# A change to a kernel

A Trainium2 kernel in Tile. Each change is traced through the code before it is run; then its result is given, and at the end why.

## The inputs

From the reference program:

~~~python
D_MODEL = 2048
BATCH = 1
SEQ = 512
DEPTH = 1
DEC_BATCH = 8
DEC_SEQ = 8
PAST_LEN = 4096
PAGE_SIZE = 128
LRU_WIDTH = D_MODEL // 2
SC_WIDTH = D_MODEL - LRU_WIDTH
LRU_HEADS = 16
LRU_HEAD_DIM = LRU_WIDTH // LRU_HEADS
LRU_CONV = 4
LRU_C = 8.0
SC_GROUPS = 16
SC_CONV = 3
IN_COLS = 2 * LRU_WIDTH + 3 * SC_WIDTH
PEER_HEADS = 8
N_KEYS = 128
N_EXPERTS = N_KEYS * N_KEYS
PEER_TOPK = 16
QUERY_DIM = 256
HALF_DIM = QUERY_DIM // 2
PEER_BLOCK = 128
EPS = 1e-6
kernel_name = "hymba_rglru_shortconv_peer_adaln_step"
_drawn_inputs = setup_inputs
def setup_inputs(seed: int = 0) -> dict:
    key = jax.random.key(seed)
    ks = jax.random.split(key, 32)
    f32 = jnp.float32
    nrm = lambda k, shape, s: jax.random.normal(k, shape, f32) * s
    d = D_MODEL
    a0 = jax.random.uniform(ks[20], (DEPTH, LRU_WIDTH), f32, 0.9, 0.999)
    sig = a0 ** (1.0 / LRU_C)
    return {
        "x_prompt": nrm(ks[0], (BATCH, SEQ, d), 1.0),
        "x_sample": nrm(ks[1], (DEC_BATCH, DEC_SEQ, d), 1.0),
        "c_prompt": nrm(ks[2], (BATCH, d), 1.0),
        "c_sample": nrm(ks[3], (DEC_BATCH, d), 1.0),
        "state_lru_h": nrm(ks[4], (DEPTH, DEC_BATCH, LRU_WIDTH), 0.5),
        "state_lru_conv": nrm(ks[5], (DEPTH, DEC_BATCH, LRU_CONV - 1, LRU_WIDTH), 1.0),
        "state_sconv": nrm(ks[6], (DEPTH, DEC_BATCH, SC_CONV - 1, SC_WIDTH), 1.0),
        "w_ada": nrm(ks[7], (DEPTH, d, 6 * d), 0.3 * d ** -0.5),
        "b_ada": nrm(ks[8], (DEPTH, 6 * d), 0.01),
        "norm1_g": 1.0 + nrm(ks[9], (DEPTH, d), 0.02),
        "norm2_g": 1.0 + nrm(ks[10], (DEPTH, d), 0.02),
        "w_in": nrm(ks[11], (DEPTH, d, IN_COLS), d ** -0.5),
        "lru_conv_w": nrm(ks[12], (DEPTH, LRU_CONV, LRU_WIDTH), LRU_CONV ** -0.5),
        "lru_conv_b": nrm(ks[13], (DEPTH, LRU_WIDTH), 0.01),
        "lru_wa": nrm(ks[14], (DEPTH, LRU_HEADS, LRU_HEAD_DIM, LRU_HEAD_DIM), LRU_HEAD_DIM ** -0.5),
        "lru_ba": nrm(ks[15], (DEPTH, LRU_WIDTH), 0.01),
        "lru_wx": nrm(ks[16], (DEPTH, LRU_HEADS, LRU_HEAD_DIM, LRU_HEAD_DIM), LRU_HEAD_DIM ** -0.5),
        "lru_bx": nrm(ks[17], (DEPTH, LRU_WIDTH), 0.01),
        "lru_lambda": jnp.log(sig / (1.0 - sig)),
        "sconv_w": nrm(ks[18], (DEPTH, SC_CONV, SC_WIDTH), SC_CONV ** -0.5),
        "gnorm_lru_g": 1.0 + nrm(ks[19], (DEPTH, LRU_WIDTH), 0.02),
        "gnorm_sc_g": 1.0 + nrm(ks[21], (DEPTH, SC_WIDTH), 0.02),
        "w_out": nrm(ks[22], (DEPTH, d, d), d ** -0.5),
        "peer_wq": nrm(ks[23], (DEPTH, d, PEER_HEADS * QUERY_DIM), d ** -0.5),
        "peer_sub_keys": nrm(ks[24], (DEPTH, 2, N_KEYS, HALF_DIM), HALF_DIM ** -0.5),
        "peer_u": nrm(ks[25], (DEPTH, N_EXPERTS, d), d ** -0.5),
        "peer_v": nrm(ks[26], (DEPTH, N_EXPERTS, d), 0.3),
        "final_g": 1.0 + nrm(ks[27], (d,), 0.02),
    }
def setup_inputs(seed=0):
    import zlib
    import numpy as np
    out = dict(_drawn_inputs(seed))
    spreads = {}
    factors = {'norm2_g': 42.897,
     'lru_ba': 30.896,
     'lru_bx': 8.0,
     'gnorm_lru_g': 92.943,
     'gnorm_sc_g': 87.816,
     'final_g': 22.396}
    for name, (base, spread) in spreads.items():
        noise = np.random.default_rng([zlib.crc32(name.encode()), seed]).standard_normal(out[name].shape)
        drawn = base * np.exp(spread * noise) if base else spread * noise
        out[name] = __import__('jax').numpy.asarray(drawn.astype(out[name].dtype))
    for name, factor in factors.items():
        out[name] = (out[name] * factor).astype(out[name].dtype)
    return out
~~~

## The kernel

This version passes the check below. Parts that the changes do not touch are left out, as marked.

~~~python
from contextlib import ExitStack
import concourse.bass as bass
from concourse import mybir
F32 = mybir.dt.float32
F32R = mybir.dt.float32r
I32 = mybir.dt.int32
U32 = mybir.dt.uint32
AF = mybir.ActivationFunctionType
ALU = mybir.AluOpType
AX = mybir.AxisListType
PSUM = bass.MemoryType.PSUM
DRAM = bass.MemoryType.DRAM
D = 2048
KD = 16
NP = 512
NB = 8
NS = 8
T = NP + NB * NS
# ... lines 19 to 21 left out
NCTX = 1 + NB
W = 1024
KW = 8
EPS = 1e-6
NEG = -3.0e38
NA = NP
# ... lines 28 to 31 left out
GROUPS = (8,) * 9 + (4,)
VQ = 4
VC = D // VQ
TC = 32
# ... lines 36 to 38 left out
RB = 5
RV = 7
ENDS = 1
LATE_K = 8
LATE = 1
PIECE = 5.5
BEHIND = 6.0
RATE = (1.0, 1.7)
PIECE_G = 6.3
HEADS_COUNTED = 4
# ... lines 49 to 55 stand in the diff
TK = 16
HD = 8
NPK = HD * TK
KM = 8
C_BADA = 0
C_N1 = 96
C_N2 = 112
C_CW = 128
C_CB = 160
C_BA = 168
# ... lines 66 to 73 left out
def build(ctx, tc, A, O, dbg=None):
    nc = tc.nc
    V, S, PE, G = nc.vector, nc.scalar, nc.tensor, nc.gpsimd
    const = ctx.enter_context(tc.tile_pool(name="const", bufs=1))
# ... lines 78 to 80 left out
    dr = ctx.enter_context(tc.tile_pool(name="dr", bufs=1, space=DRAM))
    def dump(name, ap):
        if dbg is not None and name in dbg:
            nc.sync.dma_start(dbg[name], ap)
    cols = const.tile([128, C_ALL], F32, name="cols")
    nc.sync.dma_start(cols, A["cols"])
# ... lines 87 to 94 left out
    ident = const.tile([128, 128], F32, name="ident")
    V.tensor_scalar(ident, iota, rowi, None, op0=ALU.is_equal)
    def top16_step(i, vals, idx, src):
        a = slice(0, 8) if i < 3 else slice(8, 16)
        if i in (0, 3):
            V.max(vals[:, a], src)
        elif i == 2:
            V.match_replace(src, vals[:, a], src, NEG)
        else:
            V.max_index(idx[:, a], vals[:, a], src)
# ... lines 105 to 116 left out
    def stream_w(src, nm, share=8):
        his, los = zip(*[half_w(src, nm, hf, share) for hf in range(2)])
        return his, los
# ... lines 120 to 122 left out
    def half_w(src, nm, hf, share=8):
        raw = ws.tile([128, 8, 128], F32, name=f"raw_{nm}_{hf}", tag="wraw", bufs=2)
        nc.sync.dma_start(raw, src[hf])
        return split_w(raw, nm, hf, share)
    def split_w(raw, nm, hf, share=8):
# ... lines 128 to 132 left out
    def mm3(outs, his, los, movs, ks=range(KD)):
# ... lines 134 to 150 left out
    x1d = dr.tile([128, KD, T], F32, name="x1d")
    h2d = dr.tile([NA, D], F32, name="h2d")
    mods = {}
    p1 = ExitStack()
    c1 = p1.enter_context(tc.tile_pool(name="c1", bufs=1))
    adap = p1.enter_context(tc.tile_pool(name="adap", bufs=1))
    big = p1.enter_context(tc.tile_pool(name="big", bufs=1))
    wk = p1.enter_context(tc.tile_pool(name="wk", bufs=1))
    p1p = ExitStack()
    pp = p1p.enter_context(tc.tile_pool(name="pp", bufs=2, space=PSUM))
    pst = p1p.enter_context(tc.tile_pool(name="pst", bufs=2, space=PSUM))
    pax = ExitStack()
    pa = pax.enter_context(tc.tile_pool(name="pa", bufs=1, space=PSUM))
    ct = c1.tile([128, KD, NCTX], F32, name="ct")
    nc.sync.dma_start(ct, A["ct"])
    cpad = c1.tile([128, KD, 32], F32, name="cpad")
    V.memset(cpad, 0.0)
    th = cpad[:, :, 0:NCTX]
    S.activation(th, ct, AF.Tanh, scale=0.5)
    V.tensor_scalar(th, th, 0.5, 0.5, op0=ALU.mult, op1=ALU.add)
    V.tensor_mul(th, th, ct)
    pms = {}
    wa_turn, wa_n = [0], [4]
    def wa_tile(shape, nm):
        wa_turn[0] += 1
        return adap.tile(shape, F32, name=nm, tag=f"wa{wa_turn[0] % wa_n[0]}")
    def ada_mm(j, hc, kq, stat=None):
        if kq == 0:
            pms[j, hc] = pa.tile([128, 512], F32, name=f"ada{j}_{hc}", tag="ada")
        acc = pms[j, hc]
        w = wa_tile([128, 4, 512], f"wa{j}_{hc}_{kq}")
        nc.sync.dma_start(w, A["w_ada"][kq * 512:(kq + 1) * 512, j * D + hc * 512:j * D + (hc + 1) * 512].rearrange(
            "(g p) c -> p g c", p=128) if stat is None else A[j][hc, kq])
        n = 32 if stat is None else NG
        for g in range(4):
            o = n * g % 128
            PE.matmul(acc[o:o + n, :], (cpad if stat is None else stat)[:, 4 * kq + g, :], w[:, g, :],
                      start=kq == 0 and n * g < 128, stop=kq == 3 and n * (3 - g) < 128)
        if kq == 3:
            pms[j, hc] = wk.tile([128, 512], F32, name=f"part{j}_{hc}", tag="part", bufs=1)
            with tc.high_priority():
                S.activation(pms[j, hc], acc, AF.Copy)
    def ada_out(j, hc):
        part = pms.pop((j, hc))
# ... lines 195 to 201 stand in the diff
        m = mods[j][:, 4 * hc:4 * hc + 4, :]
        def b(c):
            return col(c + 4 * hc, 4)[:, :, None].to_broadcast([128, 4, NCTX])
        V.tensor_tensor(m, pm, b(C_BADA + j * KD), op=ALU.add)
        if j in (1, 4):
            V.scalar_tensor_tensor(m, m, 1.0, b(C_N1 if j == 1 else C_N2), op0=ALU.add, op1=ALU.mult)
    def square_sum(src, k, st, nm):
        if k == 0:
            st.append(wk.tile([128, T], F32, name=f"sqa_{nm}", tag="R", bufs=1)[:, :NP])
            S.activation(st[0], src, AF.Square)
        else:
            sq = wk.tile([128, T], F32, name=f"sq_{nm}_{k}", tag="sq", bufs=2)[:, :NP]
            S.activation(sq, src, AF.Square)
            (G if k % 2 and k < 7 else V).tensor_add(st[0], st[0], sq)
    TB = [0, 128, 256, 384, T - 128]
    def norm_stats(st, n, nm, nb=QT):
        pc = (pst.tile([128, 512], F32, name=f"pc_{nm}", tag="st") if nb == QT else
              pa.tile([128, len(TB)], F32, name=f"pc_{nm}", tag="pm"))[:, :nb]
        for i, a in enumerate(TB[:nb]):
            PE.matmul(pc[:, i:i + 1], st[0][:, a:a + 128], ones[:, 0:1], start=True, stop=True)
        c = wk.tile([128, 3, len(TB)], F32, name=f"rc_{nm}", tag="rc", bufs=1)
        rstd(c[:, 0, :nb], pc, n, c[:, 1, :nb], c[:, 2, :nb])
        def spread():
            pr = [pst.tile([128, 512], F32, name=f"st_{nm}_{i}", tag="st") for i in range(1 + (nb > QT))]
            for i in range(4):
                PE.matmul(pr[0][:, i * 128:(i + 1) * 128], c[:, 0, i:i + 1].to_broadcast([128, 128]), ident,
# ... lines 228 to 230 left out
            PE.matmul(pr[1][:, :64], c[:, 0, 4:5].to_broadcast([128, 128]), ident[:, 64:], start=True, stop=True)
# ... lines 232 to 235 left out
    def split(hi, lo, src, eng=V):
        S.activation(hi, src, AF.Copy)
        eng.tensor_sub(lo, src, r32(hi))
    def ctx_b(m, k):
        if isinstance(k, slice):
            return m[:, k, 1:NCTX, None].to_broadcast([128, k.stop - k.start, NB, NS])
        return m[:, k, 1:NCTX, None].to_broadcast([128, NB, NS])
# ... lines 243 to 252 left out
    st = [wk.tile([128, T], F32, name="sqa_n1", tag="R", bufs=1)]
    sqb = wk.tile([128, T], F32, name="sqb_n1", tag="sqb", bufs=1)
    for k in range(KD):
        odd = k in (1, 3, 6, 9)
        sq = (st[0] if k == 0 else sqb if k == 1 else
              wk.tile([128, T], F32, name=f"sq_n1_{k}", tag="yg" if odd else "sq", bufs=2))
        S.activation(sq, x[:, k, :], AF.Square)
        if k > 1:
            acc = sqb if odd else st[0]
# ... lines 262 to 267 left out
    LX = 3 + NP
# ... lines 269 to 271 left out
    def early_tile(i, n, q):
        tag, bufs = EARLY[i][1][n], EARLY[i][2]
        return wk.tile([128, LX], F32, name=f"w{i + 1}{tag}{q}", tag=tag, bufs=bufs)[:, :512]
# ... lines 275 to 287 left out
    def first(e, i):
# ... lines 289 to 292 left out
        if e == 0 and i == 2:
            p_early.append(pst.tile([128, 512], F32, name="pp_y0", tag="st"))
# ... lines 295 to 299 left out
    def piece(j, e, h):
        if h == 0:
            pms[j, e] = pa.tile([128, 512], F32, name=f"ada{j}_{e}", tag="ada")
        acc = pms[j, e]
# ... lines 304 to 308 left out
        if h:
            pms[j, e] = wk.tile([128, 512], F32, name=f"part{j}_{e}", tag="part", bufs=1)
            S.activation(pms[j, e][:, :256], acc[:, :256], AF.Copy)
    def piece_out(j, e):
        part = pms.pop((j, e))
        pt = pa.tile([128, 4, 128], F32, name=f"pm{j}_{e}", tag="pm")[:, :2, :]
        for i in range(2):
            PE.transpose(pt[:, i, :], part[:, i * 128:(i + 1) * 128], ident)
        pm = wk.tile([128, 4, NCTX], F32, name=f"pms{j}_{e}", tag="pms", bufs=1)[:, :2, :]
        V.tensor_reduce(pm, pt.rearrange("p s (g n) -> p s n g", g=4)[:, :, :NCTX, :], axis=AX.X, op=ALU.add)
        if e == 0:
            mods[j] = c1.tile([128, KD, NCTX], F32, name=f"mod{j}")
# ... lines 321 to 330 left out
    def modulate2(e):
# ... lines 332 to 334 left out
        for k in (2 * e, 2 * e + 1):
            ms.append(wk.tile([128, T], F32, name=f"m_h_{k}", tag="sq", bufs=2)[:, :NP])
# ... lines 337 to 340 left out
        V.tensor_tensor(s4(m), s4(m), ctx_b(sh, kk), op=ALU.add)
# ... lines 342 to 345 left out
    for e in range(8):
# ... lines 347 to 354 left out
        if e == 0:
# ... lines 356 to 359 left out
            R = spread()
# ... lines 361 to 382 left out
    raw_x2 = [ws.tile([128, 8, 128], F32, name=f"raw_x2_{hf}", tag="wraw", bufs=2) for hf in range(2)]
    for hf in range(2):
        nc.sync.dma_start(raw_x2[hf], A["w_in"][2][hf])
    w_x2 = [split_w(raw_x2[0], "x2", 0)]
    first(6, 2)
    first(7, 0)
    w_x2.append(split_w(raw_x2[1], "x2", 1))
# ... lines 390 to 393 left out
    nc.sync.dma_start(h0, A["st_h"])
    cst = c1.tile([128, KW, NB, 3], F32, name="cst")
    nc.sync.dma_start(cst, A["st_c"])
    sst = c1.tile([128, KW, NB, 2], F32, name="sst")
    nc.sync.dma_start(sst, A["st_s"])
    gw = []
    for n in ("lru_wa", "lru_wx"):
        g = wk.tile([128, KW, 64], F32, name=f"g_{n}")
        nc.sync.dma_start(g, A[n])
        gw.append(g)
    hb = c1.tile([128, 16], F32, name="hb")
    V.tensor_scalar(hb, col(C_BA, 16), 0.5, None, op0=ALU.mult)
# ... lines 406 to 411 left out
    S.activation(t0, t0, AF.Exp, scale=-1.0)
    V.tensor_scalar(t1, t0, 2.0, None, op0=ALU.add)
# ... lines 414 to 417 left out
    for d in (15, 13, 11, 9, 7, 5, 3, 1):
        V.tensor_mul(t2, t2, t1)
        V.tensor_scalar(t2, t2, 1.0 / d, None, op0=ALU.add)
    V.tensor_mul(t2, t2, t0)
    V.tensor_scalar(sp, lam, -1.0, 0.0, op0=ALU.mult, op1=ALU.max)
    V.scalar_tensor_tensor(sp, t2, 2.0, sp, op0=ALU.mult, op1=ALU.add)
    m2sp = c1.tile([128, KW], F32, name="m2sp")
    V.tensor_scalar(m2sp, sp, -2.0, None, op0=ALU.mult)
    s_keys = wk.tile([128, 2, 128], F32, name="s_keys")
# ... lines 427 to 433 stand in the diff
        for f in pend:
            f()
# ... lines 436 to 441 stand in the diff
            if kq == 3:
                pend.append(lambda: out(j, hc))
                return True
        return not units
    def quad(n=0.25):
        credit[0] += pace[0] * n
        while credit[0] >= 1.0:
            credit[0] -= 1.0
            if aux():
                break
        if passes:
            rate[1] += rate[0] * n
            while rate[1] >= 1.0:
                rate[1] -= 1.0
# ... lines 456 to 466 stand in the diff
    LM = NP
    st_h = c1.tile([128, KW, NCTX], F32, name="o_st_h")
    st_c = c1.tile([128, KW, NCTX, 3], F32, name="o_st_c")
    st_s = c1.tile([128, KW, NCTX, 2], F32, name="o_st_s")
    hs = {}
    xcs = {}
    def wt(n, i, b=1):
        return wk.tile([128, LX], F32, name=f"{n}{i}", tag=n, bufs=b)
    def lru_conv(i, p):
        xp = wt("xp", i, 2)
        V.memset(xp[:, 0:3], 0.0)
        S.activation(xp[:, 3:3 + NP], p, AF.Copy)
        V.tensor_copy(st_c[:, i, 0, :], xp[:, NP:NP + 3])
        xc = wt("xc", i, 2)
        cw = lambda k: cols[:, C_CW + k * KW + i:C_CW + k * KW + i + 1]
        V.tensor_scalar(xc[:, :LN], xp[:, 0:LN], cw(0), cols[:, C_CB + i:C_CB + i + 1], op0=ALU.mult, op1=ALU.add)
        for k in range(1, 4):
            V.scalar_tensor_tensor(xc[:, :LN], xp[:, k:k + LN], cw(k), xc[:, :LN], op0=ALU.mult, op1=ALU.add)
        xcs[i] = xc
    gts = {}
    def lru_gate(i, j):
        xc = xcs[i]
        dst, g, hc = (wt("tr", i), gw[0], i) if j == 0 else (wt("ti", i), gw[1], KW + i)
        pg = pst.tile([128, 512], F32, name=f"pg{i}_{hc}", tag="st")
# ... lines 491 to 493 left out
        S.activation(dst[:, :LN], pg, AF.Tanh, scale=0.5, bias=hb[:, hc:hc + 1])
        gts[i, j] = dst
    def lru(i):
        xc = xcs.pop(i)
        tr, ti = gts.pop((i, 0)), gts.pop((i, 1))
        e = wt("e", i)
        a, u = tr, ti
        n = slice(0, LN)
        S.activation(tr[:, n], tr[:, n], AF.Tanh, scale=m2sp[:, i:i + 1], bias=m2sp[:, i:i + 1])
# ... lines 503 to 507 left out
        S.activation(e[:, n], e[:, n], AF.Sqrt, scale=-1.0)
        V.scalar_tensor_tensor(u[:, n], ti[:, n], 1.0, xc[:, n], op0=ALU.add, op1=ALU.mult)
        V.scalar_tensor_tensor(u[:, n], u[:, n], 0.5, e[:, n], op0=ALU.mult, op1=ALU.mult)
        h = wt("hs", i, 2)
        V.tensor_tensor_scan(h[:, n], a[:, n], u[:, n], 0.0, op0=ALU.mult, op1=ALU.add)
        V.tensor_copy(st_h[:, i, 0:1], h[:, NP - 1:NP])
        hs[i] = h
# ... lines 515 to 521 left out
    def sc_c(i, p):
        sc_t[i] = wk.tile([128, T], F32, name=f"scc{i}", tag="yg", bufs=2)[:, :NP]
        S.activation(sc_t[i], p, AF.Copy)
    def sc_x(i, p):
        cx = wt("xp", f"c{i}", 2)
        V.memset(cx[:, 0:2], 0.0)
        V.tensor_mul(cx[:, 2:2 + NP], p, sc_t[i])
        V.tensor_copy(st_s[:, i, 0, :], cx[:, NP:NP + 2])
        cv = wt("xc", f"c{i}", 2)
        w = lambda k: cols[:, C_SW + k * KW + i:C_SW + k * KW + i + 1]
        V.tensor_scalar(cv[:, :LM], cx[:, :LM], w(0), None, op0=ALU.mult)
        for k in range(1, 3):
            V.scalar_tensor_tensor(cv[:, :LM], cx[:, k:k + LM], w(k), cv[:, :LM], op0=ALU.mult, op1=ALU.add)
        sc_t[i] = cv[:, :LM]
    def sc_b(i, p):
        V.tensor_mul(o[:, KW + i, :], p, sc_t[i])
# ... lines 538 to 542 left out
    def turned_s(j, hc):
        part = pms.pop((j, hc))
        pt = pa.tile([128, 4, 128], F32, name=f"pm{j}_{hc}", tag="pm")
# ... lines 546 to 551 left out
    def s_x(g, j, hc):
        pt = turned_s(j, hc)
        ii = slice(4 * g, 4 * g + 4)
        xp = scr(0, 352).rearrange("p (i b w) -> p i b w", i=4, b=NB)
# ... lines 556 to 567 left out
        pg = pst.tile([128, 512], F32, name=f"spg{g}", tag="st")
# ... lines 569 to 579 left out
        S.activation(t, t, AF.Tanh, scale=0.5)
# ... lines 581 to 587 left out
        V.scalar_tensor_tensor(e, tr, 2.0, e, op0=ALU.mult, op1=ALU.mult)
        V.tensor_scalar(r9(a)[:, :, 1:], r8(e), 1.0, None, op0=ALU.add)
        V.scalar_tensor_tensor(e, e, 2.0, e, op0=ALU.add, op1=ALU.mult)
        S.activation(e, e, AF.Sqrt, scale=-1.0)
        V.scalar_tensor_tensor(ti, ti, 1.0, xc, op0=ALU.add, op1=ALU.mult)
# ... lines 593 to 595 left out
        V.tensor_tensor_scan(h, a, u, 0.0, op0=ALU.mult, op1=ALU.add)
# ... lines 597 to 632 left out
        pc = pa.tile([128, 4, 128], F32, name=f"pc_s{n}", tag="pm")[:, 0, :NG * n]
# ... lines 634 to 646 left out
        V.tensor_tensor(s4(t), s4(turned_s(j, hc)), ctx_b(mods[2], kk), op=ALU.mult)
# ... lines 648 to 652 left out
    def s_modulated():
        xs = samp["x"]
        V.tensor_tensor(xs, xs, scr(1152, NG)[:, None, :].to_broadcast([128, KD, NG]), op=ALU.mult)
        V.tensor_tensor(s4(xs), s4(xs), ctx_b(mods[4], slice(0, KD)), op=ALU.mult)
        V.tensor_tensor(s4(xs), s4(xs), ctx_b(mods[3], slice(0, KD)), op=ALU.add)
        samp["q"] = wk.tile([128, KD, NG], F32, name="s_q", tag="so", bufs=1)
        c = adap.tile([128, 2048], F32, name="s_choice", tag="wa3")
        at = [0]
# ... lines 661 to 680 left out
        pc = pst.tile([128, 512], F32, name=f"s_sc{j}", tag="st")
# ... lines 682 to 696 left out
    def s_resolve():
# ... lines 698 to 709 left out
        V.tensor_scalar(u, a, 8.0, 16.0, op0=ALU.mult, op1=ALU.add)
        V.scalar_tensor_tensor(t, a, 16.0, u, op0=ALU.mult, op1=ALU.min)
        V.tensor_scalar(u, a, 2.0, 46.0, op0=ALU.mult, op1=ALU.add)
        V.tensor_tensor(t, t, u, op=ALU.min)
# ... lines 714 to 725 left out
        V.tensor_reduce(sm, t, axis=AX.X, op=ALU.add)
        V.reciprocal(sm, sm)
        V.tensor_tensor(s_gwt.rearrange("p (h k) -> p h k", h=4), t, sm[:, :, None].to_broadcast([128, 4, TK]), op=ALU.mult)
    def s_passes():
        pax.close()
        h = hTx.enter_context(tc.tile_pool(name="s_hT", bufs=1, space=PSUM)).tile([128, D], F32, name="s_hT")
        for k in range(KD):
            for o_ in (0, NG):
                PE.matmul(h[o_:o_ + NG, k * 128:(k + 1) * 128], samp["x"][:, k, :], ident, start=True, stop=True)
        held = {}
        def fetch(j):
# ... lines 737 to 754 stand in the diff
        units.extend((j, hc, kq, lambda: samp[stat], out) for kq in range(4))
    samp["h"] = s_h
    ada(2, 0, 2)
    for f, g, hc in ((s_x, 0, 0), (s_x, 1, 1), (s_y, 0, 2), (s_y, 1, 3), (s_c, 0, 6), (s_s, 0, 8), (s_b, 0, 4), (s_c, 1, 7), (s_s, 1, 9), (s_b, 1, 5)):
        sam("w_in_s", hc, "h", lambda j, hc, f=f, g=g: f(g, j, hc))
    for hc in range(1, 4):
        ada(2, hc)
    for hc in range(4):
        sam("w_out_s", hc, "o", s_out)
    for j in (4, 3):
        for hc in range(4):
            ada(j, hc)
    ada(5, 0)
# ... lines 768 to 778 stand in the diff
    for i in range(KW):
# ... lines 780 to 797 stand in the diff
    st0, st = [], []
    for i in range(KW):
# ... lines 800 to 812 stand in the diff
    for k in range(KW):
        split(hv[0][:, k, :], hv[1][:, k, :], o[:, k, :], G if k % 2 else V)
    def out_half(k, hf, cut=None):
        hi, lo = half_w(A["w_out"][k], f"o{k}", hf)
        ks = range(8 * hf, 8 * hf + 8)
        for part in (ks[:cut], ks[cut:]) if cut else (ks,):
            mm3([p_out[k]], (hi, hi), (lo, lo), movs, part)
            yield
    p_out = [pp.tile([128, 512], F32, name=f"pp_o{k}", tag="pp") for k in range(2)]
    list(out_half(0, 0))
    spread = norm_stats(st, W, "g1")
    rest_o = out_half(1, 0, 5)
    next(rest_o)
    R = spread()
# ... lines 827 to 833 left out
    dump("o", o)
    x1 = big.tile([128, KD, NP], F32, name="x1", tag="big")
    st = []
    g1 = mods[2]
    q_pre = []
    def preload_q():
        for i in range(2):
            raw, hi, lo = (wt(n, f"q0{i}", b)[:, :512] for n, b in (("tr", 1), (("ti", 1), ("xc", 2))[i], (("e", 1), ("xc", 2))[i]))
            nc.sync.dma_start(raw, A["wq"][0][0][:, 4 * i:4 * i + 4, :].rearrange("p k c -> p (k c)"))
# ... lines 843 to 867 stand in the diff
            for w, pick in ((wh, 0), (wh, 1), (wl, 0)):
                PE.matmul(out, w, halves[i][pick](k), start=k == 0 and w is wh and pick == 0, stop=k == KD - 1 and w is wl)
# ... lines 870 to 876 stand in the diff
    xk = wk.tile([128, T], F32, name=f"xk{k}", tag="yg", bufs=2)[:, :NP]
    nc.sync.dma_start(xk, A["xt"][:, k, :NP])
    w_o = lambda k: (his[k // 8][:, k % 8, :], los[k // 8][:, k % 8, :])
    sq = wk.tile([128, T], F32, name="sq_n2_last", tag="sq", bufs=2)[:, :NP]
    rc = wk.tile([128, 3, len(TB)], F32, name="rc_n2", tag="rc", bufs=1)
    idr = wk.tile([128, 512], F32, name="idr", tag="part", bufs=1)[:, :128].bitcast(F32R)
    V.tensor_copy(idr, ident)
    def sums(pc, blocks):
        for i in blocks:
            PE.matmul(pc[:, i:i + 1], st[0][:, TB[i]:TB[i] + 128], ones[:, 0:1], start=True, stop=True)
    def rstd_part(pc, z):
        rstd(rc[:, 0, z], pc[:, z], D, rc[:, 1, z], rc[:, 2, z])
    def spread_part(pr, blocks):
        for j, i in enumerate(blocks):
            PE.matmul(pr[:, j * 128:(j + 1) * 128], rc[:, 0, i:i + 1].to_broadcast([128, 128]), ident, start=True, stop=True)
    span = ((0, HT), (HT, NP))
    held = {}
    def scaled(i, k, R):
        a, b = span[i]
        m = held[i, k] = wt(("hs", "xp")[k // 2 % 2], f"m_h2_{i}_{k}", 2)[:, :b - a]
        V.tensor_mul(m, x1[:, k, a:b], R)
        S.activation(hv[0][:, k, a:b], m, AF.Identity, bias=mods[3][:, k, 0:1])
    def rest(i, k):
        a, b = span[i]
        V.scalar_tensor_tensor(hv[1][:, k, a:b], held.pop((i, k)), mods[3][:, k, 0:1], r32(hv[0][:, k, a:b]), op0=ALU.add, op1=ALU.subtract)
    at = {}
    def mods_to(i, k, R):
        while at.get(i, 0) <= k:
            n = at.setdefault(i, 0)
# ... lines 906 to 909 left out
            at[i] += 1
    part_mm(p[0][:, :HT], 0, w_o, range(KD))
    V.scalar_tensor_tensor(x1[:, k, :HT], p[0][:, :HT], g1[:, k, 0:1], xk[:, :HT], op0=ALU.mult, op1=ALU.add)
    S.activation(sq[:, :HT], x1[:, k, :HT], AF.Square)
# ... lines 914 to 922 left out
    S.activation(w_second[0], raw, AF.Copy)
    V.tensor_sub(w_second[1], raw, r32(w_second[0]))
    RA = wk.tile([128, T], F32, name="RA", tag="yg", bufs=2)[:, :HT]
    S.activation(RA, pr[:, :HT], AF.Copy)
# ... lines 927 to 932 left out
    psum = {}
    class Held:
        def tile(self, shape, dt, name, tag, bufs):
            pool, t = {"u0": (pp, "pp"), "u1": (pp, "pp"), "g": (pst, "st"), "wide": (wide2, "wide")}[tag]
            return pool.tile(shape, dt, name=name, tag=t)
# ... lines 938 to 941 left out
    def pbank(tag, nm, bufs):
        if tag == "u":
            u_turn[0] += 1
            tag, bufs = f"u{u_turn[0] % 2}", 1
        return psum["p"].tile([128, 512], F32, name=nm, tag=tag, bufs=bufs)
# ... lines 947 to 955 left out
    def q_load(j):
        if j < len(parts_q):
            h, p, hf = parts_q[j]
            qraw[j] = ws.tile([128, 8, 128], F32, name=f"raw_q{h}{p}_{hf}", tag="wraw", bufs=2)
            nc.sync.dma_start(qraw[j], A["wq"][2 * h + p][hf])
    def q_conv(j):
        if j < len(parts_q):
            h, p, hf = parts_q[j]
# ... lines 964 to 971 left out
    def turned(i, q, wide=None):
        wide = wide or pair_banks(f"wide{q}_{i}")
        for b in range(2):
            for k in range(4):
                for z in range(2):
                    c0 = (2 * i + b) * 128
# ... lines 978 to 981 left out
    def stored(i, q, wide):
# ... lines 983 to 985 left out
        for b in range(2):
            c0 = (2 * i + b) * 128
# ... lines 988 to 1040 left out
    V.tensor_scalar(iota1, iota, 1.0, None, op0=ALU.add)
# ... lines 1042 to 1055 left out
    V.tensor_scalar(words, words, rowi, pw, op0=ALU.is_le, op1=ALU.mult)
# ... lines 1057 to 1075 left out
    rq = p2q.enter_context(tc.tile_pool(name="rq", bufs=1))
# ... lines 1077 to 1079 left out
    def score(h, z):
        c0 = tiles[z]
# ... lines 1082 to 1123 left out
        V.tensor_scalar(u, a, 8.0, 16.0, op0=ALU.mult, op1=ALU.add)
        V.scalar_tensor_tensor(t, a, 16.0, u, op0=ALU.mult, op1=ALU.min)
        V.tensor_scalar(u, a, 2.0, 46.0, op0=ALU.mult, op1=ALU.add)
        V.tensor_tensor(t, t, u, op=ALU.min)
# ... lines 1128 to 1150 left out
        for _ in gen:
# ... lines 1152 to 1158 left out
    for i, (_, _, c) in enumerate(GT):
# ... lines 1160 to 1163 left out
    row_log, slots_now, held_by = [], [RB], {}
# ... lines 1165 to 1167 left out
    def new_row(nm):
        s_ = free_slot()
        if s_ is None:
            s_ = min(range(slots_now[0]), key=lambda x: held_by[x])
        k = held_by[s_] = len(row_log)
        row_log.append(False)
        return (gp if s_ < RB else pools["vx"]).tile([128, D], F32, name=nm, tag=f"row{s_}", bufs=1), k
# ... lines 1175 to 1179 left out
        row_log[k] = True
# ... lines 1181 to 1185 left out
    b0 = 0
# ... lines 1187 to 1229 left out
    at = {"l": 0, "c": 0}
# ... lines 1231 to 1257 left out
        V.tensor_scalar(low, iota, rowi, None, op0=ALU.is_lt)
# ... lines 1259 to 1291 left out
    clock = {"pe": 0.0, "dve": 4.0}
# ... lines 1293 to 1295 left out
    def weave(steps, n):
        for i, _ in enumerate(steps):
            if i % 2 and cand_left and next(cand_left[0], "end") == "end":
                cand_left.pop(0)
            if i + 1 == n:
                break
    def dve_jobs(until):
        while clock["dve"] <= until:
            if picks:
                h, s_, z = picks.pop(0)
                st_ = choose_steps(h, s_, z)
                weave(st_, 11)
                while cand_left:
                    run(cand_left.pop(0))
                cand_left.append(st_)
                dur = 3.75
                if (h, z) == (HEADS_COUNTED - 1, QT - 1):
                    chain_at[0] = max(clock["dve"], clock["pe"]) + dur + 1.5
            elif cand_left:
                run(cand_left.pop(0))
                dur = 1.0
            elif fill:
                g = fill[0]
                if next(g, "end") == "end":
                    fill.pop(0)
# ... lines 1321 to 1323 left out
            clock["dve"] = max(clock["dve"], clock["pe"]) + dur
    def dve_now(job, dur):
        job()
        clock["dve"] = max(clock["dve"], clock["pe"]) + dur
    def slot():
        if todo_s and len(picks) < 3:
            h, z = todo_s.pop(0)
            picks.append((h, score(h, z), z))
            if h == HEADS_COUNTED - 1 and z == QT - 1:
                fill.extend(resolve(i, 0) for i in range(QT))
            clock["pe"] += 0.3
        if chain and chain_at[0] is not None and clock["pe"] >= chain_at[0]:
            on_pe, on_dve, dur = chain.pop(0)
            on_pe()
            dve_now(on_dve, dur)
# ... lines 1339 to 1348 stand in the diff
            if e == 3:
                q_conv(2 * n + 2)
                if n == len(seq) - 1:
                    ahead(1, 0)
            if (n, e) == (0, 5):
                norms_square()
            if (n, e) == (1, 5):
                norms_sum()
                dve_now(norms_power, 1.0)
            if e == 4 and p == 0 and 1 < h <= RB + 1:
# ... lines 1359 to 1363 left out
    assert not todo_s and not chain
    while picks or cand_left or fill:
        dve_jobs(clock["dve"])
# ... lines 1367 to 1370 left out
    def count():
        m = nd["m"] = rt.tile([128, 3, QT], F32, name="nd_m")
        fc = rq.tile([128, 2, NA], F32, name="flags", tag="oh", bufs=2)
        fl, code = fc[:, 0, :], fc[:, 1, :]
        tm = rq.tile([128, 2, NA], F32, name="flags_t", tag="oh", bufs=2)
# ... lines 1376 to 1378 left out
        V.tensor_scalar(t1.bitcast(I32), t1.bitcast(I32), 15, None, op0=ALU.bitwise_and)
# ... lines 1380 to 1386 left out
        V.tensor_tensor(t0.bitcast(I32), t0.bitcast(I32), t1.bitcast(I32), op=ALU.logical_shift_right)
        V.tensor_scalar(t0.bitcast(I32), t0.bitcast(I32), 1, None, op0=ALU.bitwise_and)
        V.tensor_copy(fl, t0.bitcast(I32))
        V.scalar_tensor_tensor(code, i1, 128.0, i2, op0=ALU.mult, op1=ALU.add)
        V.scalar_tensor_tensor(code, code, 1.0, fl, op0=ALU.add, op1=ALU.mult)
# ... lines 1392 to 1400 left out
        for _ in range(2):
            yield None
    def sort():
# ... lines 1404 to 1413 left out
        pt = pbank("g", "tokp", 2)
# ... lines 1415 to 1430 left out
        pt = pbank("g", "tokq", 2)
# ... lines 1432 to 1468 left out
    def slots(i):
        p0, n, c = GT[i]
        R = Rs.pop(i)
# ... lines 1472 to 1502 left out
    fetches, uses = [], []
    h_fetch = set()
    dots = {0: s_dots}
    after = []
    def flush(n):
        while after and after[0][0] <= n:
            after.pop(0)[1]()
    def gather_u(i):
        p0, n, c = GT[i]
        held, st = {}, {}
# ... lines 1513 to 1521 left out
        def fetch(j):
            held[j] = new_row(f"u{i}_{j}")
            take(held[j][0], A["u"], rows_i[i][:, j:j + 1])
# ... lines 1525 to 1537 left out
    def gather_v(i, a0=0, c=None):
        c = c or GT[i][2]
        n = GT[i][1]
        held, st = {}, {}
        def fetch(j):
            held[j] = new_row(f"v{i}_{j}")
            take(held[j][0], A["v"], rows_i[i][:, j:j + 1])
        def add(j):
            r, a = held.pop(j)
            row_log[a] = True
            if j == a0 and a0:
                st["a"] = psum["p"].tile([128, D], F32, name=f"accB{i}_{a0}", tag="hT", bufs=1)
                old, b = held.pop("old")
                V.scalar_tensor_tensor(st["a"], r, dots[i][:, j:j + 1], old, op0=ALU.mult, op1=ALU.add)
                row_log[b] = True
                return
            if j == 0:
                S.activation(dots[i], dots[i], AF.Gelu_apprx_tanh)
                V.tensor_mul(dots[i], dots[i], gwt[i])
                st["a"] = psum["p"].tile([128, D], F32, name=f"accB{i}", tag="hT", bufs=1)
# ... lines 1558 to 1563 left out
            row_log[a] = False
            if not i:
                after.append([gu[0] + 2, lambda: G.dma_start(accs, r)])
                after.append([gu[0] + 6, lambda: row_log.__setitem__(a, True)])
# ... lines 1568 to 1571 left out
            for o in range(0, 128, n):
                after.append([gu[0] + 4 + 4 * (o > 0), lambda o=o: out(o)])
            after.append([gu[0] + 3 + 4 * (128 // n), lambda: row_log.__setitem__(a, True)])
        def fetch_old():
            held["old"] = new_row("accs_old")
            G.dma_start(held["old"][0], accs)
        if a0:
            fetches.append(fetch_old)
            uses.append(lambda: None)
        for j in range(a0, c):
            fetches.append(lambda j=j: fetch(j))
            uses.append(lambda j=j: add(j))
    VO = ((0,) if SPLIT_S else ()) + (3, 1, 2, 4, 5)
    bound = {}
    for i in range(len(GT)):
        if i:
            gather_u(i)
        else:
            gather_v(0, 0, SPLIT_S)
        bound[i] = len(uses)
    ready = [bound[0]]
    NU = len(uses)
# ... lines 1594 to 1599 stand in the diff
            fetch_to(min(len(fetches), gu[0] + (RB - 1 if slots_now[0] == RB else RV - 2), lim))
            uses[gu[0]]()
            gu[0] += 1
            flush(gu[0])
    def fetch_to(n):
        while gf[0] < n and row_free():
            fetches[gf[0]]()
            gf[0] += 1
    def load_group(sg):
        acts[sg] = ep.tile([128, SG, NA], F32, name=f"actr{sg}", tag="actr", bufs=1)
# ... lines 1610 to 1613 left out
    def weigh(sg):
        a = acts[sg].rearrange("p i (c t) -> p i c t", t=TC)
        V.tensor_tensor(a, a, gsb.pop(sg).rearrange("p c (i t) -> p i c t", t=TC), op=ALU.mult)
    kept = []
    def weigh_kept(j):
        if j == 0:
            acts[1] = ep.tile([128, SG, NA], F32, name="actr1", tag="actr", bufs=1)
        g = gsb[1] if j < SG - 1 else gsb.pop(1)
        V.tensor_tensor(acts[1][:, j, :].rearrange("p (c t) -> p c t", t=TC),
                        kept.pop(0).rearrange("p (c t) -> p c t", t=TC),
                        g[:, :, j * TC:(j + 1) * TC], op=ALU.mult)
    def halve(sg, part, a=0, b=SG):
# ... lines 1626 to 1629 left out
        if part == 0:
            S.activation(hi, acts[sg][:, a:b, :], AF.Copy)
# ... lines 1632 to 1636 left out
    g2 = mods[5]
    fin = {}
    mids = {}
    def mid(n):
        for f in mids.pop(n, ()):
            f()
        if R1 is not None and gk and n % 2 == 0:
            g_eight(n)
    def u_half(n, i, c):
        hi, lo = parts.pop(n)
        if c == 0:
            fin["pu"] = pbank("u", f"pu{i}", 2)
# ... lines 1649 to 1663 left out
    def v_column(n, gi, q, bl, first, last, kq):
# ... lines 1665 to 1668 left out
        end = gi == len(GROUPS) - 1
# ... lines 1670 to 1722 left out
    def token_norm(sq, n, nm, pool, banks):
# ... lines 1724 to 1733 left out
        R = fin["t"][2] if nm == "a" else pool.tile([128, n], F32, name=f"Rf{nm}")
# ... lines 1735 to 1737 left out
    def finish_b():
# ... lines 1739 to 1757 left out
        R = yield from token_norm(sqs, NG, "b", vp, (ph[:, 1024:1536], ph[:, 1536:2048]))
# ... lines 1759 to 1763 left out
    def choice():
# ... lines 1765 to 1790 left out
        itp = p2.enter_context(tc.tile_pool(name="itp", bufs=1, side="right"))
        for j in range(3):
            it.append(itp.tile([128, NA], F32, name=f"it{j}"))
        for i in range(QT):
            if i == 2:
                yield None
            pt = pbank("g", f"ptr{i}", 2)
# ... lines 1798 to 1804 left out
        with tc.tile_pool(name="rsort", bufs=1, side="right") as pools["rsort"]:
# ... lines 1806 to 1826 left out
        for out, src, j in ((ops, gk["o"], 1), (wr, gk["w"], 0)):
# ... lines 1828 to 1841 left out
    def g_out(b, pg):
        c, b0 = divmod(b, TC // 4)
# ... lines 1844 to 1862 left out
    spare, due_g = -BEHIND, 0.0
    R1 = R2 = None
# ... lines 1865 to 1879 left out
    for n in range(NU2):
        _, i, c = stream[n]
        ahead(n + 3, n + 2)
        spare += PIECE if R1 is None else PIECE_G
        scaled = gm[2]
        if R1 is not None:
# ... lines 1886 to 1894 left out
            while n > R1 + 5 and gm[2] < min(gm[4], scaled + 4):
# ... lines 1896 to 1898 left out
        even, waits = R2 is not None, False
        while spare > 0 and R2 is None:
            cost = next(steps1 if R1 is None else steps2, "end")
            if cost == "end":
                if R1 is None:
                    R1 = n
# ... lines 1905 to 1907 left out
            if cost is None:
                waits = True
                break
            spare -= cost
        if not even:
            if since is None and ready[0]:
                since = n
            if since is not None and n == since + 1:
                fetch_to(RB - 1)
            if R1 is not None and n > R1 + 1 and gf[0] in h_fetch and gf[0] <= gu[0] + 2:
                fetch_to(gf[0] + 1)
# ... lines 1919 to 1925 stand in the diff
                spare = min(spare, 3.0)
            G0 = gu[0]
        else:
            gather_to(G0 + (NU + EARLY_V - G0) * (n - R2 - (1 - EASE) * max(0, n - E0)) / (EASE * (NU2 - 1) + (1 - EASE) * E0 - R2))
        if n == E0:
            assert not pair and not stg
            put(len(puts))
            p2.close()
            epx = ctx.enter_context(ExitStack())
# ... lines 1935 to 1954 left out
    vp = ctx.enter_context(tc.tile_pool(name="vp", bufs=1, side="right"))
    acc = vp.tile([128, KD, NA], F32, name="acc")
# ... lines 1957 to 1959 left out
    gather_to(NV0)
# ... lines 1961 to 1968 left out
    for sg in range(2, L // SG):
# ... lines 1970 to 1972 left out
        assert h_ >= free and h_ >= hi_at + 13, (sg, h_, free, hi_at)
        jobs.setdefault(max(hi_at, 2), []).append(lambda sg=sg: load_weights(sg))
        jobs.setdefault(hi_at + 4, []).append(lambda sg=sg: load_group(sg))
# ... lines 1976 to 1981 left out
        for kq in range(KD // VQ):
# ... lines 1983 to 2000 left out
        for kq in range(KD // VQ):
# ... lines 2002 to 2035 left out
    R = drive(token_norm(fin["sq"], NA, "a", vp, banks))
# ... lines 2037 to 2047 left out
    with tc.If(any_ > 0), tc.tile_pool(name="fb", bufs=1) as fp:
        io1 = fp.tile([128, 128], F32, name="f_io1")
        V.tensor_scalar(io1, iota, 1.0, None, op0=ALU.add)
# ... lines 2051 to 2091 left out
        for k in range(KD):
# ... lines 2093 to 2095 left out
            xk = fp.tile([128, NA], F32, name=f"f_x{k}", tag="x", bufs=2)
# ... lines 2097 to 2104 left out
        R = drive(token_norm(sqs, NA, "f", fp, norm_banks("f")))
# ... lines 2106 to 2108 left out
def layout(inp):
# ... lines 2110 to 2113 left out
    def wt(w):
        return c(w.reshape(2, KD // 2, 128, -1, 128).transpose(3, 0, 2, 1, 4))
# ... lines 2116 to 2157 left out
def kernel(**inputs):
# ... lines 2159 to 2164 left out
    A = {n: nc.dram_tensor(n, a.shape, mybir.dt.from_np(a.dtype), kind="ExternalInput").ap()
# ... lines 2166 to 2171 left out
~~~

## The check

Each version is built for the chip and then run in the instruction-level simulator with its race detector on. The run must end, and the outputs must be finite and agree with the reference within bounds. A version can fail by a data race, a semaphore race, a deadlock, NaN or inf, wrong values, a read of memory that it has not written, or a refusal by the build. The simulator fills memory that was never written with NaN and refuses most reads of bytes that still belong to an earlier tile. Tile gives a tile its slot at its first write; tiles of one tag take their slots in the order in which the code first writes them, while other ready work may be reordered; a deadlock over slots is found when the kernel is built.

## Change 1, to the kernel above

~~~diff
--- before.py
+++ after.py
@@ -49,7 +49,7 @@
 LAG = 3
 PAIRS = 8
 EARLY_V = 0
-SPLIT_S = 40
+SPLIT_S = 32
 EASE = 0.7
 HB = 4
 SB = 10
@@ -195,7 +195,9 @@
         pt = pa.tile([128, 4, 128], F32, name=f"pm{j}_{hc}", tag="pm")
         for s in range(4):
             PE.transpose(pt[:, s, :], part[:, s * 128:(s + 1) * 128], ident)
-        pm = wk.tile([128, 4, NCTX], F32, name=f"pms{j}_{hc}", tag="pms", bufs=1)
+        ada_end(j, hc, pt, wk)
+    def ada_end(j, hc, pt, pool):
+        pm = pool.tile([128, 4, NCTX], F32, name=f"pms{j}_{hc}", tag="pms", bufs=1)
         V.tensor_reduce(pm, pt.rearrange("p s (g n) -> p s n g", g=4)[:, :, :NCTX, :], axis=AX.X, op=ALU.add)
         if hc == 0:
             mods[j] = (const if j == 5 else c1).tile([128, KD, NCTX], F32, name=f"mod{j}")
@@ -427,7 +429,7 @@
     nc.sync.dma_start(s_keys, A["keys"])
     o = big.tile([128, KD, NP], F32, name="o", tag="big")
     units, pend = [], []
-    pace, credit = [4.0], [0.0]
+    pace, credit = [6.0], [0.0]
     passes, rate = [], [0.0, 0.0]
     hTx = ExitStack()
     def aux():
@@ -436,6 +438,9 @@
         pend.clear()
         while units and callable(units[0]):
             units.pop(0)()
+        if units and units[0] is None:
+            units.pop(0)
+            return True
         if units:
             j, hc, kq, stat, out = units.pop(0)
             ada_mm(j, hc, kq, stat and stat())
@@ -456,11 +461,22 @@
                 if next(passes[0], "end") == "end":
                     passes.clear()
                     break
-    def project(src, nm, w=None):
-        his, los = zip(*w) if w else stream_w(src, nm)
+    def w_of(nm):
+        return A["w_out"][int(nm[1:])] if nm[0] == "o" else A["w_in"][{"x": 0, "y": 8, "b": 16, "c": 24, "s": 32}[nm[0]] + int(nm[1:])]
+    turns = [f"{a}{i + b}" for i in range(6) for a, b in (("x", 2), ("y", 1))] + ["y7", "c0", "s0", "b0"]
+    turns += [f"{a}{i}" for i in range(1, KW) for a in "csb"] + [""] + [f"o{k}" for k in range(2, KD)]
+    begun = {}
+    def begin(nm):
+        if nm:
+            begun[nm] = half_w(w_of(nm), nm, 0)
+    def project(nm, w=None):
+        w = w or [begun.pop(nm, None) or half_w(w_of(nm), nm, 0), half_w(w_of(nm), nm, 1)]
+        his, los = zip(*w)
         p = pp.tile([128, 512], F32, name=f"pp_{nm}", tag="pp")
         for q in range(2):
             mm3([p], his, los, movs, range(8 * q, 8 * q + 8))
+            if q:
+                begin(turns[turns.index(nm) + 1])
             quad(0.5)
         return p
     LN = NP
@@ -737,18 +753,17 @@
             if j < NPK // 2:
                 held[j] = adap.tile([128, D], F32, name=f"s_u{j}", tag=f"wa{j % 4}")
                 take(held[j], A["u"], s_rows[:, j:j + 1])
-        for j in range(3):
+        for j in range(2):
             fetch(j)
         yield
         for j in range(NPK // 2):
-            fetch(j + 3)
+            fetch(j + 2)
             r = held.pop(j)
             V.scalar_tensor_tensor(r, r, 1.0, h, op0=ALU.mult, op1=ALU.mult, accum_out=s_dots[:, j:j + 1])
             yield
     def s_begin():
         passes.append(s_passes())
-        rate[0] = 2.2
-        pace[0] = 2.0
+        rate[0] = 2.8
     def ada(j, hc, a=0):
         units.extend((j, hc, kq, None, ada_out) for kq in range(a, 4))
     def sam(j, hc, stat, out):
@@ -768,11 +783,9 @@
     units.insert(len(units) - 3, s_modulated)
     for hc in range(4):
         sam("wq_s", hc, "x", s_query)
-    for hc in range(1, 4):
-        ada(5, hc)
-        if hc == 1:
-            units.insert(len(units) - 1, s_resolve)
-    units.append(s_begin)
+    units += [None, s_resolve, s_begin]
+    cpd = dr.tile([128, KD, 32], F32, name="cpd")
+    nc.sync.dma_start(cpd, cpad)
     gate_act(0, p_early[2])
     lru_conv(0, p_early[0])
     px = p_early[1]
@@ -780,18 +793,18 @@
         if i + 1 < KW:
             lru_conv(i + 1, px)
         if i + 2 < KW:
-            px = project(A["w_in"][i + 2], f"x{i + 2}", None if i else w_x2)
+            px = project(f"x{i + 2}", None if i else w_x2)
         if i != KW - 2:
             lru_gate(i, 0)
         if i + 1 < KW:
-            py = project(A["w_in"][KW + i + 1], f"y{i + 1}")
+            py = project(f"y{i + 1}")
             gate_act(i + 1, py)
         else:
             sc_c(0, pc0)
-            ps0 = project(A["w_in"][32], "s0")
+            ps0 = project("s0")
         if i == KW - 2:
             lru_gate(i, 0)
-            pc0 = project(A["w_in"][24], "c0")
+            pc0 = project("c0")
         lru_gate(i, 1)
         lru(i)
         gate(i)
@@ -800,13 +813,13 @@
         square_sum(o[:, i, :], i, st0, "g0")
     for i in range(KW):
         if i:
-            sc_c(i, project(A["w_in"][24 + i], f"c{i}"))
-        sc_x(i, project(A["w_in"][32 + i], f"s{i}") if i else ps0)
+            sc_c(i, project(f"c{i}"))
+        sc_x(i, project(f"s{i}") if i else ps0)
         if i == 1:
             R = spread()
             for k in range(KW):
                 normed(k, R)
-        sc_b(i, project(A["w_in"][16 + i], f"b{i}"))
+        sc_b(i, project(f"b{i}"))
         if i == 0:
             spread = norm_stats(st0, W, "g0")
         square_sum(o[:, KW + i, :], i, st, "g1")
@@ -843,25 +856,26 @@
             S.activation(hi.bitcast(F32R), raw, AF.Copy)
             G.tensor_sub(lo.bitcast(F32R), raw, hi)
             q_pre.append([x.bitcast(F32R).rearrange("p (k c) -> p k c", c=128) for x in (hi, lo)])
+    rate[0] = 1.8
     for k in range(KD - 1):
         if k == KD - 3:
             preload_q()
         if k < 2:
             list(out_half(k, 1))
+            if k:
+                begin("o2")
             quad(0.5)
             p = p_out[k]
         else:
-            p = project(A["w_out"][k], f"o{k}")
+            p = project(f"o{k}")
         xk = wk.tile([128, T], F32, name=f"xk{k}", tag="yg", bufs=2)[:, :NP]
         nc.sync.dma_start(xk, A["xt"][:, k, :NP])
-        V.scalar_tensor_tensor(x1[:, k, :], p, g1[:, k, 0:1], xk, op0=ALU.mult, op1=ALU.add)
-        nc.sync.dma_start(x1d[:, k, :NP], x1[:, k, :])
-        square_sum(x1[:, k, :], k, st, "n2")
-        S.activation(x1[:, k, :], x1[:, k, :], AF.Copy, scale=mods[4][:, k, 0:1])
-    assert not units and not pend
-    for f in passes:
-        for _ in f:
-            pass
+        xn = wt(("xp", "hs")[k % 2], f"n{k}", 2)[:, :NP]
+        V.scalar_tensor_tensor(xn, p, g1[:, k, 0:1], xk, op0=ALU.mult, op1=ALU.add)
+        square_sum(xn, k, st, "n2")
+        S.activation(x1[:, k, :], xn, AF.Copy, scale=mods[4][:, k, 0:1])
+        nc.scalar.dma_start(x1d[:, k, :NP], xn)
+    assert not units and not pend and (not passes or next(passes[0], "end") == "end")
     def part_mm(out, i, wts, ks):
         for k in ks:
             wh, wl = wts(k)
@@ -870,7 +884,7 @@
     va = ExitStack()
     va.enter_context(tc.manual_schedule(engines={mybir.EngineType.DVE, mybir.EngineType.Activation}))
     k = KD - 1
-    his, los = zip(*[half_w(A["w_out"][k], f"o{k}", hf, 8 - 8 * hf) for hf in range(2)])
+    his, los = zip(begun.pop(f"o{k}"), half_w(A["w_out"][k], f"o{k}", 1, 0))
     raw = ws.tile([128, 8, 128], F32, name="raw_q00_1", tag="wraw", bufs=2)
     nc.sync.dma_start(raw, A["wq"][0][1])
     p = [pp.tile([128, 512], F32, name=f"pp_o{k}{i}", tag="pp") for i in range(2)]
@@ -1339,10 +1353,46 @@
             chain_at[0] = clock["dve"] + 3.0
         dve_jobs(clock["pe"] + 2.5)
         clock["pe"] += 1.57
+    cq = rq.tile([128, KD, 32], F32, name="cq")
+    nc.sync.dma_start(cq, cpd)
+    m5, m5w = {}, {}
+    def m5_load(a):
+        if 0 <= a < 12:
+            hc, kq = 1 + a // 4, a % 4
+            r, m5w[a, 0] = new_row(f"w5_{a}")
+            m5w[a] = r.rearrange("p (g c) -> p g c", g=4), m5w.pop((a, 0))
+            nc.sync.dma_start(m5w[a][0], A["w_ada"][kq * 512:(kq + 1) * 512, 5 * D + hc * 512:5 * D + (hc + 1) * 512].rearrange(
+                "(g p) c -> p g c", p=128))
+    def m5_out(hc):
+        pt = pbank("u", f"pm5_{hc}", 2).rearrange("p (s c) -> p s c", s=4)
+        for s in range(4):
+            PE.transpose(pt[:, s, :], m5[hc][:, s * 128:(s + 1) * 128], ident)
+        dve_now(lambda: ada_end(5, hc, pt, rq), 0.8)
+    def m5_step(a):
+        if 0 <= a <= 12 and a % 4 == 0:
+            if a:
+                m5_out(a // 4)
+            if a < 12:
+                m5["acc"] = pbank("u", f"ada5_{a // 4}", 2)
+        if 0 <= a < 12:
+            hc, kq = 1 + a // 4, a % 4
+            w, r = m5w.pop(a)
+            for g in range(4):
+                PE.matmul(m5["acc"][32 * g:32 * g + 32, :], cq[:, 4 * kq + g, :], w[:, g, :], start=kq == 0,
+                          stop=kq == 3)
+            row_log[r] = True
+            clock["pe"] += 1.0
+            if kq == 3:
+                m5[hc] = rq.tile([128, 512], F32, name=f"part5_{hc}", tag="part5", bufs=1)
+                S.activation(m5[hc], m5["acc"], AF.Copy)
     query_out(0, 0, pq0)
+    m5_load(0)
     for n, (h, p) in enumerate(seq):
         pq = query_banks(h, p)
         for e in range(8):
+            if e == 6:
+                m5_step(n - 1)
+                m5_load(n + 1)
             his, los = ([x[i] for x in (qpart[2 * n], qpart.get(2 * n + 1, (None, None)))] for i in range(2))
             mm3([pq], his, los, movs, range(2 * e, 2 * e + 2))
             slot()
@@ -1594,6 +1644,13 @@
     for i in VO:
         gather_v(i, 0 if i else SPLIT_S)
     gf, gu = [0], [0]
+    def gather_early(n, lim):
+        at = gu[0]
+        fetch_to(min(len(fetches), at + RB, lim))
+        while gu[0] < min(int(n), lim, gf[0], at + 2):
+            uses[gu[0]]()
+            gu[0] += 1
+            flush(gu[0])
     def gather_to(n, lim=1 << 30):
         n = min(int(n), lim)
         while gu[0] < min(n, len(uses)):
@@ -1919,7 +1976,7 @@
             if since is not None and n > since + 2:
                 due_g += RATE[R1 is not None] + (0.7 if waits and spare > 4.5 else 0.0)
             g0 = gu[0]
-            gather_to(due_g, ready[0])
+            (gather_to if R1 is not None else gather_early)(due_g, ready[0])
             due_g = min(due_g, gu[0] + 1.0)
             spare -= 2.4 * (gu[0] - g0)
             if waits:
~~~

### Trace

1. The diff, in order:
   - `SPLIT_S` goes from 40 to 32, so `gather_v(0, 0, SPLIT_S)` and `gather_v(i, 0 if i else SPLIT_S)` split elsewhere.
   - `ada_end(j, hc, pt, pool)` is cut out of `ada_out`; tag `pms` now comes from the given pool.
   - `pace` becomes 6.0. `aux` accepts a `None` unit.
   - `turns`, `begin` and `project(nm)` fetch half 0 of the next weights early (`wraw` and the split tags).
   - `s_passes` prefetches 2 rows instead of 3 (tags `wa0` to `wa3`); the rate is 2.8, later 1.8.
   - `ada(5, 1..3)` leaves the units. `cpad` is saved to DRAM tile `cpd`.
   - The out-projection loop uses a new tile `xn` (tags `xp`, `hs`), and its store moves to the scalar queue. The drain of `passes` becomes an assert.
   - `cq`, `m5_load`, `m5_step` and `m5_out` compute the rest of `mods[5]` in the query loop, with row slots, two "u" banks and `rq` tags `cq`, `part5`, `pms`.
   - `gather_early` replaces `gather_to` before `R1`.

2. Does `turns` follow the real call order? The first loop at i=0 calls x2, y1; at i=5 x7, y6; at i=6 y7, then c0; at i=7 s0. The second loop at i=0 calls b0, then c1, s1, b1 and so on to b7. The list holds x2, y1, ..., x7, y6, y7, c0, s0, b0, c1, s1, b1, ..., b7, "", o2 to o15. After b7 the name is "", so nothing starts, and `out_half` runs o0 and o1 itself. `begin("o2")` comes at k=1; `project("o14")` begins o15, which `begun.pop(f"o{k}")` takes at k=15. Every begun half is popped once.

3. Does the early half upset slot order? `begin` stands after the current `mm3` on q=1, so both halves of the current weights have their reads in the code before the next half 0 is written. The order stays hf0, hf1, hf0, hf1. The tags in `split_w` are left out; the sequence of halves is the old one, so rotation does not change. `w_of("x2")` to `w_of("s7")` give indices 2 to 39, the same as the old calls.

4. Do the units finish, and in what order? Units: 2 + 40 + 12 + 16 + 32 + 4 + 16 = 122, then `None, s_resolve, s_begin`. Each `quad(0.5)` adds 3 credits and breaks at a finished group: the first quad does 2, then three groups take four quads, so 30 groups end at about quad 41. The next `aux` call runs the last `s_query` from `pend`, meets `None` and returns. The following one runs `s_resolve` and `s_begin`. So `pax.close()` comes after the last use of `pa` by a unit. PSUM then is `pp` 2 + `pst` 2 + `s_hT` 4 = 8 banks.

5. Does the new assert on `passes` hold? Projects before the output part: 15 + 22 = 37, or 74 quads. Passes start near quad 43: 32 quads × 1.4 = 44.8 steps. The output part has 2 + 13 × 2 = 28 quads × 0.9 = 25.2. The total is 70. The generator yields once plus 64 times, so 65 steps and a 66th that ends it; the assert itself accepts 65. The margin is about four steps, and any `quad` in a left-out line only adds.

6. `fetch(j + 2)` with tags `wa{j % 4}`: at j=0 rows 0, 1, 2 are held; at j=61 the fetch of 63 is the last, then the guard stops it. Prefetch became shallower, so no slot is needed sooner. `s_choice` on `wa3` meets row 3 only at j=1, after `s_resolve`.

7. `xn`: k even takes `xp`, odd `hs`, two slots each. `V.scalar_tensor_tensor` writes it; `square_sum`, the ACT copy and the store read it. Is another tile of these tags live? The convolution and scan tiles were consumed before the output loop; `preload_q` uses `tr`, `ti`, `e`, `xc`. The later `scaled` tiles on `hs`/`xp` wait for the stores by Tile's release. The store no longer reads `x1`, so the scaling into `x1` has no write-after-read on the DMA. The Trainium skill's DMA page allows plain DMAs from ACT.

8. `cpd`: `cpad` is memset, then columns 0 to 8 become silu(c), all before the DMA. `cq` is loaded from the DRAM tile, whose dependency Tile tracks. So `cq` is written in full, zeros in columns 9 to 31, even though the pool `c1` may be gone.

9. The m5 loop by hand. `m5_load(0)` precedes it. n=0: step(-1) does nothing, load(1). n=1: step(0) takes the accumulator, uses row 0, frees it; load(2). n=4: step(3) stops the group and copies to `part5_1`. n=5: step(4) calls `m5_out(1)`, then takes a new accumulator. n=12: step(11). n=13: step(12) calls `m5_out(3)`. Eight heads by two parts without the first give 15 trips, n up to 14, so every column is made. `seq` itself is left out.

10. Flags: in `ada_mm` with n=32, `n * g` is at most 96, so start is `kq == 0` for all four g, as in `m5_step`. Do four starts in one bank clear one another? Output rows 32g lie in different quadrants, and the Trainium skill (PSUM) confines the clearing to the quadrants written. It closes. `mods[5]` exists from `ada(5, 0)` in `const`, so hc = 1 to 3 write its columns 4 to 15, before the final use `g2 = mods[5]`.

11. Banks: the accumulator lives for four trips on `u`. If only m5 draws "u" here, turns alternate: accumulator u1, transpose u0, accumulator u1 again, each after the former was copied. If `query_banks` and `score` both also drew "u", there would be three live banks for the two slots of `pp`, and PE would wait on its own later matmul. Those lines are left out; no printed line in this loop takes "u".

12. Rows: at most two m5 rows are live, and `row_log[r] = True` frees them. The branch for `1 < h <= RB + 1` is left out; whether it holds rows cannot be read. `rq` gains tiles of 2048 + 2048 + 144 bytes before padding; its total cannot be formed.

13. `gather_early` stops uses at `gf[0]`, so no use precedes its fetch, and `fetch_to` asks `row_free()`. With 32 the first part ends at `bound[0] = 32`, and the second starts at j=32 with `old`: `accs` carries the sum. Each of the 64 is added once.

14. Weighing: the riskiest new access is the long-held accumulator bank on "u", with the extra row slots beside it; the printed lines show no second "u" user before `u_half`. The pass count of 70 against 65 and the flags per quadrant close the other doubts. What remains is a slot deadlock or space behind left-out lines. The forecast is that the version passes.

Verdict before the run: it passes the check (chance of passing: 71 in 100).

### Result

The version passed the check. It also gave the right result on a Trainium2 chip.

## Why change 1 passed

A near version read memory that it had not written, or went out of bounds:

~~~text
RuntimeError: Attempt to read data for psum tensor ada5_0_7522 (id: 205) accessed memory that's potentially conflicting with
  - qa000_6814 (line 951, 
~~~

From that version to this one:

~~~diff
--- before.py
+++ after.py
@@ -1379,6 +1379,6 @@
             w, r = m5w.pop(a)
             for g in range(4):
-                PE.matmul(m5["acc"][32 * g:32 * g + 32, :], cq[:, 4 * kq + g, :], w[:, g, :], start=kq == 0 and g == 0,
-                          stop=kq == 3 and g == 3)
+                PE.matmul(m5["acc"][32 * g:32 * g + 32, :], cq[:, 4 * kq + g, :], w[:, g, :], start=kq == 0,
+                          stop=kq == 3)
             row_log[r] = True
             clock["pe"] += 1.0
~~~

The change could most easily have broken in `m5_step`, where one PSUM bank holds four sums at once: `PE.matmul(m5["acc"][32 * g:32 * g + 32, :], ..., start=kq == 0, stop=kq == 3)`. Each g writes its own 32 partitions, so each is its own quadrant and needs its own start. The Trainium skill's PSUM page says that a starting matmul clears the written-bits only over the bank and the quadrants it writes; a matmul without it adds wherever the bit is set.

The near version had `start=kq == 0 and g == 0`. Only partitions 0 to 31 were restarted. For g = 1 to 3 the first matmul (kq = 0) would accumulate onto whatever the bank held where the bits are set. The message fits that: the read for `ada5_0_7522` touched bytes of `qa000_6814`, whose name suggests an earlier query tile. The instruction is not named; the g = 1 matmul at kq = 0 is the likely one. The only lines that differ are start and stop, and by that page stop has no observable effect on hardware.

On a chip the near version, not run there, would by the same page add stale query sums in three quadrants where their bits are set.

`ada_mm` already restarts each quadrant, through `start=kq == 0 and n * g < 128` with n = 32.

The trace in hindsight. The deciding step is 10: four starts in one bank, one per quadrant, which is the line the near version lacked. The counts in steps 4, 5 and 12 hold: 122 units, quad 41, 70 steps against 65, and 2048 + 2048 + 144 bytes. Step 9's 15 trips, step 11's sole use of "u" and step 13's 64 columns rest on left-out lines (`seq`, `query_banks`, `score`, `GT`); step 8's closing of `c1` is a guess. The message shows that `qa000` earlier held bytes of the accumulator's bank; step 11's condition stayed unproved, since its lines are left out. The result settles its deadlock doubt and the space doubts of steps 12 and 14.

To carry over. When one PSUM bank gathers several matmul sums in different 32-partition quadrants, check that the first matmul into each quadrant carries the start flag, not only the first into the bank.
